# A change to a kernel

A Trainium2 kernel in raw Bass. Each change is traced through the code before it is run; then its result is given, and at the end why.

## The inputs

From the reference program:

~~~python
D_MODEL = 1024
BATCH = 1
SEQ = 128
DEPTH = 2
DEC_BATCH = 1
DEC_SEQ = 512
PAST_LEN = 128
GRID_W = 64
CONV_WIDTH = 256
NA_HEADS = 4
NA_HEAD_DIM = 64
NA_WIDTH = NA_HEADS * NA_HEAD_DIM
NA_KH = 8
NA_KW = 16
MLA_HEADS = 4
MLA_Q_LORA = 256
MLA_KV_LORA = 128
MLA_NOPE_DIM = 64
MLA_ROPE_DIM = 32
MLA_V_DIM = 64
MLA_WIDTH = MLA_HEADS * MLA_V_DIM
FN_GROUPS = 4
FN_GROUP_DIM = 64
FN_WIDTH = FN_GROUPS * FN_GROUP_DIM
MIX_WIDTH = CONV_WIDTH + NA_WIDTH + MLA_WIDTH + FN_WIDTH
PROJ_SIZES = (CONV_WIDTH, CONV_WIDTH, CONV_WIDTH, NA_WIDTH, NA_WIDTH, NA_WIDTH, MLA_Q_LORA, MLA_KV_LORA, MLA_ROPE_DIM, FN_WIDTH)
PROJ_WIDTH = sum(PROJ_SIZES)
N_EXPERTS = 16
N_EXPERT_GROUPS = 4
EXPERTS_PER_GROUP = N_EXPERTS // N_EXPERT_GROUPS
TOP_K = 2
EXPERT_FF = 256
ROPE_THETA = 10000.0
Q_BLOCK = 128
EPS = 1e-6
NEG_INF = -1e30
kernel_name = 'hybrid_flow_conv_na_mla_fnet_moe_step'
~~~

The reference program's inputs, by name, type and shape:

~~~text
x_prompt: float32 [1, 128, 1024]
x_sample: float32 [1, 512, 1024]
cache_na_k: float32 [1, 2, 4, 128, 64]
cache_na_v: float32 [1, 2, 4, 128, 64]
cache_mla_ckv: float32 [1, 2, 128, 128]
cache_mla_krope: float32 [1, 2, 128, 32]
c: float32 [1, 1024]
c_ctx: float32 [1024]
w_ada: float32 [2, 1024, 6144]
b_ada: float32 [2, 6144]
norm1: float32 [2, 1024]
norm2: float32 [2, 1024]
w_in: float32 [2, 1024, 2208]
conv_w: float32 [2, 3, 256]
na_rpb: float32 [2, 4, 15, 31]
mla_gq: float32 [2, 256]
mla_wq_up: float32 [2, 256, 384]
mla_gkv: float32 [2, 128]
mla_wkv_up: float32 [2, 128, 512]
w_fn: float32 [2, 256, 256]
w_out: float32 [2, 1024, 1024]
w_router: float32 [1024, 16]
b_router: float32 [16]
w1: float32 [2, 16, 1024, 256]
w3: float32 [2, 16, 1024, 256]
w2: float32 [2, 16, 256, 1024]
norm_f: float32 [1024]
~~~

## The kernel

This version passes the check below. Parts that the changes do not touch are left out, as marked.

~~~python
from contextlib import ExitStack
import numpy as np
import concourse.bass as bass
from concourse import mybir
F32 = mybir.dt.float32
I32 = mybir.dt.int32
ALU = mybir.AluOpType
ACT = mybir.ActivationFunctionType
AX = mybir.AxisListType
P = 128
DEPTH = 2
D = 1024
KD = D // P
N_LAT = 512
N_CTX = 128
N_TOK = N_LAT + N_CTX
GRID_W = 64
GRID_H = N_LAT // GRID_W
TL = N_LAT // P
TT = N_TOK // P
HEADS = 4
HD = 64
# ... lines 23 to 25 left out
QK = HD + ROPE
NE = 16
FF = 256
EPS = 1e-6
# ... lines 30 to 34 left out
SLOT = 2048
# ... lines 36 to 46 left out
        self.sem, self.per_layer = sem, per_layer
    def at(self, layer, n):
        return layer * self.per_layer + n
# ... lines 50 to 56 left out
    def add(self, key, banks=1, drains=1):
# ... lines 58 to 181 left out
def mixer_kernel(nc, A, O):
    plan = psum_plan()
    ctx = ExitStack()
    with ctx:
# ... lines 186 to 191 left out
        def view(at, *shape, parts=P, p0=0):
            n = int(np.prod(shape))
            v = arena[p0:p0 + parts, at:at + n]
            if len(shape) == 2:
                return v.rearrange("p (a b) -> p a b", a=shape[0])
            if len(shape) == 3:
                return v.rearrange("p (a b c) -> p a b c", a=shape[0], b=shape[1])
            return v
        def ints(name, *shape):
            return ctx.enter_context(nc.sbuf_tensor(name, [P, *shape], I32))
        x = view(cut(TT * D), TT, D)
        at_h = cut(KD * N_TOK)
        hT = view(at_h, KD, N_TOK)
# ... lines 205 to 211 stand in the diff
        h2T = view(at_y, KD, N_TOK)
        y_2nd = view(at_y, TT, D)
        at_ring = cut(RING * SLOT)
        slot = [view(at_ring + s * SLOT, SLOT) for s in range(RING)]
        def ring(s, *shape, slots=1):
            return view(at_ring + s * SLOT, *shape)
        ident = view(cut(P), P)
        before = view(cut(P), P)
# ... lines 220 to 228 left out
        minus_half = view(cut(1), 1)
# ... lines 230 to 236 left out
        mod_s = view(cut(2 * KD), 2, KD)
        mod_a = view(cut(2 * KD), 2, KD)
# ... lines 239 to 241 left out
        stat = view(cut(4 * TT), 4, TT)
        rstd = view(cut(4 * TT), 4, TT)
# ... lines 244 to 247 left out
        gates = view(cut(2 * TT), 2, TT)
        at_a = cut(HEADS * 768 + 2 * N_TOK)
# ... lines 250 to 258 left out
        at_c = cut(2720)
# ... lines 260 to 269 left out
        at_d = cut(HEADS * N_TOK + 2 * 768 + 9 * 256)
# ... lines 271 to 275 left out
        rows = view(at_d, 3, 2, D)
        at_g = cut(HEADS * 3 * 256)
        bias = view(at_g, HEADS, 3, 256)
# ... lines 279 to 300 left out
        q_up = view(at_c, 2, 384)
        tmp4 = view(cut(4 * 64), 4, 64)
        sq_junk = tmp4.rearrange("p a b -> p (a b)")
# ... lines 304 to 310 stand in the diff
            return view(r_at[0] - int(np.prod(shape)), *shape)
        r_log = rcut(N_TOK)
# ... lines 313 to 338 left out
        y_d = nc.dram_tensor("expert_out", (NE * P + P, D), F32, kind="Internal").ap()
# ... lines 340 to 344 left out
        def sem(name):
            return ctx.enter_context(nc.semaphore(name))
        def per_layer(name, n):
            return Signal(sem(name), n)
        psum_full = sem("psum_full")
# ... lines 350 to 375 left out
        mods_scaled = per_layer("mods_scaled", 1)
        mods_out = per_layer("mods_out", 16)
# ... lines 378 to 387 stand in the diff
        kv_squares = per_layer("kv_squares", 2 * TT)
        ckv_raw = per_layer("ckv_raw", TT)
# ... lines 390 to 413 left out
        y_first = sem("y_first")
        x_done = sem("x_done")
        cond_step = sem("cond_step")
        y_final = sem("y_final")
        y_out = sem("y_out")
        normf_in = sem("normf_in")
# ... lines 420 to 427 left out
        y_chain = sem("y_chain")
# ... lines 429 to 438 left out
        def wait(eng, sem, value):
            eng.wait_ge(sem, value)
            if eng is nc.gpsimd or eng is nc.sync:
                eng.sem_inc(passed, 1)
# ... lines 443 to 447 left out
        def place(l, key):
            _, b, banks, _ = plan.where[l, key]
            return ps[:, b * BANK:(b + banks) * BANK]
        def filled(eng, l, key):
            n, b, banks, _ = plan.where[l, key]
            wait(eng, psum_full, n)
            return ps[:, b * BANK:(b + banks) * BANK]
        copies = {}
        def bank_of(l, key):
            copies[l, key] = copies.get((l, key), 0) + 1
            return psum_copied[plan.where[l, key][1]]
# ... lines 459 to 482 left out
        def _(sp):
# ... lines 484 to 493 left out
            turns = sp.alloc_register("turns_loaded")
# ... lines 495 to 498 left out
            for l in range(DEPTH):
                for n, chunk in enumerate(CHUNKS):
# ... lines 501 to 523 left out
                    else:
                        dst = ring(s, 2, D)
                        src = A["w_out"][bass.ds(l, 1), i * 2 * P:(i + 1) * 2 * P, :]
                        src = src.rearrange("a (k p) n -> p (a k) n", p=P)
                    sp.dma_start(dst, src).then_inc(chunk_in[s].sem, 16)
                    if chunk == ("wT", 0):
                        sp.dma_start(view(at_a, 2 * TL * N_HALF), A["c_dft"]).then_inc(dft_in.sem, 16)
# ... lines 531 to 536 stand in the diff
                    used(sp, l, NCH - 6)
                    load_ahead(1)
                    used(sp, l, NCH - 5)
                    load_ahead(2)
                    filled(sp, l, ("mlO", 1, 0))
# ... lines 542 to 548 left out
                def load_up(e, b, ahead):
                    wait(sp, up_full, sp.snap(done, min_val=0, max_val=160) + ahead + 1)
# ... lines 551 to 554 left out
                def load_down(e, b, ahead):
                    wait(sp, dn_full, sp.snap(done, min_val=0, max_val=160) + ahead + 1)
                    sp.dma_start(ring(X2[b], 2, D), A["w2"][bass.ds(l, 1), bass.ds(e, 1), :, :]
                                 .rearrange("a b (k p) n -> p (a b k) n", p=P)).then_inc(x2_in[b], 16)
                def expert_rounds():
# ... lines 560 to 576 left out
                    with sp.Fori(1, n_rounds * (NE // 2) - 1):
                        rest_of_pair()
                        sp.reg_add(pair_up, pair, 2)
                        sp.reg_mod(pair_up, pair_up, NE)
                        load_up(sp.snap(pair_up, min_val=0, max_val=NE - 2), 0, 2)
                        load_down(sp.snap(pair, min_val=0, max_val=NE - 2) + 1, 1, 1)
                        sp.reg_mov(pair, pair_up)
                        sp.reg_add(done, done, 2)
                    rest_of_pair()
# ... lines 586 to 593 stand in the diff
        def _(pool):
            pool.memset(w_r, 0.0).then_inc(setup_done, 1)
            pool.memset(minus_half, -0.5)
            pool.memset(zeros, 0.0).then_inc(setup_done, 1)
            pool.wait_ge(setup_done, 2)
            pool.dma_start(w_r[:, :, 0:NE], A["w_router"].rearrange("(k p) e -> p k e", p=P)).then_inc(router_in, 16)
            pool.dma_start(y_d[NE * P:NE * P + P, :], zeros).then_inc(spare_zeroed, 16)
# ... lines 601 to 605 left out
            done = pool.alloc_register("experts_done_pool")
            turns = pool.alloc_register("turns_done_pool")
            pool.reg_mov(done, 0)
            pool.reg_mov(turns, 0)
            def inverse_root(n, i, t, root):
                pool.tensor_scalar(stat[:, i, t:t + 1], stat[:, i, t:t + 1], EPS, None, ALU.add).then_inc(eps_added, 1)
# ... lines 612 to 628 stand in the diff
                for r in range(GRID_H):
                    pool.dma_start(tab[:, r, OFF0:OFF0 + N_DC, :],
                                   A["rpb_t"][bass.ds(l, 1), :, :, GRID_H - 1 - r:2 * GRID_H - 1 - r]
                                   .rearrange("a h c k -> (a h) c k")).then_inc(tab_in.sem, 16)
                pool.dma_start(masks, A["c_masks"]).then_inc(bias_in.sem, 16)
                pool.dma_start(gq, A["gq_c"][bass.ds(l, 1)].rearrange("a p k -> (a p) k")).then_inc(small_in.sem, 16)
                pool.dma_start(gkv, row(A["mla_gkv"], 0, P, P)).then_inc(small_in.sem, 16)
                pool.dma_start(w_fn, A["w_fn"][bass.ds(l, 1)].rearrange("a (k p) n -> p (a k) n", p=P)).then_inc(small_in.sem, 16)
                pool.dma_start(wq_up, A["mla_wq_up"][bass.ds(l, 1)].rearrange("a (k p) n -> p (a k) n", p=P)).then_inc(small_in.sem, 16)
                pool.dma_start(wkv_up, A["mla_wkv_up"][bass.ds(l, 1)].rearrange("a p n -> (a p) n")).then_inc(small_in.sem, 16)
                pool.dma_start(ckvT[:, 512:640], A["ckv_t"][bass.ds(l, 1)].rearrange("a p n -> (a p) n")).then_inc(small_in.sem, 16)
# ... lines 640 to 647 left out
                for h in range(HEADS):
                    pool.dma_start(bias[:, h, :, :], bias_d[:, h].rearrange("c r k n -> c r (k n)")).then_inc(bias_in.sem, 16)
# ... lines 650 to 657 left out
                pool.dma_start(h_d.rearrange("(e r p) d -> p r e d", e=NE, r=ROUNDS)[:, 0],
                               view(at_d, D).unsqueeze(1).broadcast_to((P, NE, D))).then_inc(slots_zeroed.sem, 16)
                pool.dma_start(k_n[:, :, 512:640], A["nk_t"][bass.ds(l, 1)].rearrange("a p k n -> (a p) k n")).then_inc(kv_cache_in.sem, 16)
# ... lines 661 to 668 stand in the diff
                filled(pool, l, ("fnA", 1, 1))
                for h in range(HEADS):
                    pool.dma_start(k_m[64:96, h, 512:640], A["krope_t"][bass.ds(l, 1)].rearrange("a p n -> (a p) n")).then_inc(krope_in.sem, 16)
                copied(pool, l, ("pT", 5))
                for g in range(2):
                    pool.dma_start(b_ada2[:, g, :], ada_bias[:, 1 + g, :].unsqueeze(1).broadcast_to((4, 32, 512)))\
# ... lines 675 to 683 left out
                pool.dma_start(n2q[0:64, :], A["norm2"][bass.ds(l, 1)].rearrange("a (j n) -> (a j) n", j=2)
                               .unsqueeze(1).broadcast_to((2, 32, 512))).then_inc(n2q_in.sem, 16)
# ... lines 686 to 688 left out
                for u, (kind, h, t) in enumerate(UNITS[:SMALL]):
                    wait(pool, inv_ready.sem, inv_ready.at(l, u + 1))
                    pr = probs[:, u % 4, 0:WIDTH[kind]]
                    pool.tensor_scalar(pr, pr, rowinv[:, u % 4:u % 4 + 1], None, ALU.mult).then_inc(probs_ready.sem, 1)
# ... lines 693 to 696 left out
                filled(pool, l, ("nacO", 1, TL))
                for n, (g, half) in enumerate([(0, 0), (1, 0), (0, 1)]):
                    for c in range(2):
                        pool.dma_start(rows[:, n, c, :].rearrange("p (j n) -> p j n", j=2), mod_row(g, half, c))\
# ... lines 701 to 707 stand in the diff
                    pool.tensor_tensor(h2[:, t, :], h2[:, t, :], rows[:, 2, t // TL, :], ALU.add).then_inc(h2_ready.sem, 1)
                wait(pool, x_mixed.sem, x_mixed.at(l, TT))
                for c in range(2):
                    pool.dma_start(rows[:, 0, c, :].rearrange("p (j n) -> p j n", j=2), mod_row(1, 1, c))\
# ... lines 712 to 717 left out
                for t in range(TT):
                    for a in range(2):
                        pool.indirect_dma_start(
                            out=h_d, out_offset=bass.IndirectOffsetOnAxis(ap=pos_i[:, a * TT + t:a * TT + t + 1], axis=0),
                            in_=h2[:, t, :], in_offset=None).then_inc(scattered.sem, 16)
                wait(pool, routed.sem, routed.at(l, 1))
                wait(pool, scattered.sem, scattered.at(l, 16 * 2 * TT))
                def rounds():
                    n_rounds = pool.value_load(rounds_i[0:1, 0:1], min_val=1, max_val=5)
                    with pool.Fori(0, n_rounds) as r:
# ... lines 728 to 745 left out
                        for e in range(NE - 4, NE):
                            store(e, e % 2)
                        for b in range(2):
# ... lines 749 to 765 stand in the diff
            for s in (hsT_full, up_full, dn_full):
                pe.sem_inc(s, CREDIT)
            pe.sem_inc(ys_low, CREDIT)
# ... lines 769 to 775 stand in the diff
            for l in range(DEPTH):
                def modulation(out, g, ks):
                    for k in ks:
# ... lines 779 to 782 left out
                    ins.then_inc(psum_full, 1)
                if l == 0:
# ... lines 785 to 793 left out
                    pe.sem_inc(psum_full, 1)
# ... lines 795 to 798 left out
                    for i in range(4):
                        ins = tr(out[:, i * P:(i + 1) * P], mods[:, i * P:(i + 1) * P], ident)
                    ins.then_inc(psum_full, 1)
# ... lines 802 to 811 stand in the diff
                    for k in range(KD):
                        mm(out[:, 0:416], hT[:, k, t * P:(t + 1) * P], w_n[k // 2][:, k % 2, 0:416],
                           start=(k == 0), stop=(k == KD - 1))
                def narrow_high(t):
                    out = place(l, ("pN", t))
                    for k in range(KD):
# ... lines 818 to 824 stand in the diff
                    if t + 1 < TT:
                        columns_of(t + 1)
                    narrow_high(t)
                def wide(m):
# ... lines 829 to 832 left out
                    ins.then_inc(psum_full, 1)
                def fourier_columns(ch):
                    for cs in range(2):
# ... lines 836 to 839 left out
                        mm(out[:, N_HALF:N_F], nat[:, TL, lo:lo + P], dft_c[:, cs, :], start=True, stop=True)\
                            .then_inc(psum_full, 1)
                def fourier_rows(o):
# ... lines 843 to 847 left out
                    ins.then_inc(psum_full, 1)
# ... lines 849 to 1082 left out
                def rounds():
                    pe.wait_ge(routed.sem, routed.at(l, 1))
                    pe.sem_inc(passed, 1)
                    n_rounds = pe.value_load(rounds_i[0:1, 0:1], min_val=1, max_val=5)
                    with pe.Fori(0, n_rounds):
# ... lines 1088 to 1094 left out
                                tokens(base, 2 * i + 2 + b, b)
                                down(base, 2 * i + b, b)
                                up(base, 2 * i + 2 + b, b)
# ... lines 1098 to 1104 stand in the diff
            for n, (dst, src) in enumerate([(ident, A["c_ident"]), (before, A["c_before"]), (ones, A["c_ones"]),
                                            (chan, A["c_chan"]), (rope, A["c_rope"]), (b_r, A["b_router"]),
                                            (slot_base, A["c_slot"]), (count16, A["c_count"]),
                                            (count4, A["c_count"]), (limits, A["c_limits"]),
                                            (spare_row, A["c_spare"])]):
# ... lines 1110 to 1115 left out
            act.activation(c_exp, c_raw, ACT.Exp, scale=-1.0).then_inc(cond_exp, 1)
            act.wait_ge(x_in, 16 * TT)
            done = act.alloc_register("experts_done_act")
# ... lines 1119 to 1134 stand in the diff
                    for k in range(4, KD):
                        ins = act.activation(hT[:, k, t * P:(t + 1) * P], out[:, k * P:(k + 1) * P], ACT.Identity,
                                             scale=mod_a[:, c, k:k + 1], bias=mod_s[:, c, k:k + 1])
                    ins.then_inc(bank_of(l, ("hT", t)), 1)
                def narrow(t):
                    out = filled(act, l, ("pN", t))
                    act.wait_ge(kv_squares.sem, kv_squares.at(l, 2 * t))
                    act.activation(sq_junk, out[:, 512:768], ACT.Square, scale=256 ** -0.5,
                                   accum_out=stat[:, 1, t:t + 1]).then_inc(kv_squares.sem, 1)
                    act.activation(nat[:, t, :], out[:, 512:1024], ACT.Copy).then_inc(bank_of(l, ("pN", t)), 1)
                    act.wait_ge(ckv_raw.sem, ckv_raw.at(l, t + 1))
                    act.wait_ge(kv_squares.sem, kv_squares.at(l, 2 * t + 1))
                    act.activation(sq_junk[:, 0:P], ckv_n[:, t, :], ACT.Square, scale=P ** -0.5,
                                   accum_out=stat[:, 2, t:t + 1]).then_inc(kv_squares.sem, 1)
                def conv_gate(c):
# ... lines 1150 to 1152 left out
                    act.activation(c_sb, out[:, 0:N_TOK], ACT.Copy).then_inc(bank_of(l, ("pT", 3 * c)), 1)
                def query(p):
                    out = filled(act, l, ("pT", 6 + p))
                    act.activation(q_n[0:64, 2 * p, :], out[0:64, 0:N_TOK], ACT.Copy)
                    act.activation(q_n[64:128, 2 * p + 1, :], out[64:128, 0:N_TOK], ACT.Copy)\
                        .then_inc(bank_of(l, ("pT", 6 + p)), 1)
                def odd_part(o):
                    out = filled(act, l, ("fnY", o))
                    act.activation(odd_y[:, o, :], out[:, BANK:BANK + N_F], ACT.Copy).then_inc(odd_ready.sem, 1)
                def query_up(t):
                    out = filled(act, l, ("qup", t))
# ... lines 1164 to 1170 stand in the diff
                    narrow(t)
                conv_gate(0)
                act.wait_ge(small_in.sem, small_in.at(l, small_in.per_layer))
                for cs in range(2):
                    out = filled(act, l, ("fnw", cs))
                    act.activation(wf[:, cs, :, :], out[:, 0:512].rearrange("p (a b) -> p a b", a=2), ACT.Copy)\
                        .then_inc(bank_of(l, ("fnw", cs)), 1)
                act.wait_ge(bias_ready.sem, bias_ready.at(l, 1))
                for ch in range(2):
                    out = filled(act, l, ("fnA", ch, 1))
                    act.activation(dftT[:, 1, ch, :], out[:, 0:N_F], ACT.Copy).then_inc(bank_of(l, ("fnA", ch, 1)), 1)
                conv_gate(1)
                for kk in range(2):
                    out = filled(act, l, ("cqT", kk))
                    act.activation(cqT[:, kk, :], out[:, 0:N_TOK], ACT.Copy, scale=gq[:, kk:kk + 1])\
                        .then_inc(bank_of(l, ("cqT", kk)), 1)
# ... lines 1187 to 1189 left out
                ins.then_inc(bank_of(l, "krT"), 1)
                for p in range(2):
                    out = filled(act, l, ("kup", p))
                    act.activation(k_m[0:64, 2 * p, :], out[0:64, 0:768], ACT.Copy)
                    act.activation(k_m[0:64, 2 * p + 1, :], out[64:128, 0:768], ACT.Copy).then_inc(bank_of(l, ("kup", p)), 1)
# ... lines 1195 to 1209 left out
                for step in range(len(UNITS) + LEAD):
                    if step < len(UNITS):
# ... lines 1212 to 1215 left out
                        if kind == "na":
                            act.wait_ge(max_ready.sem, max_ready.at(l, u + 1))
                            act.activation(pr, pr, ACT.Exp, bias=negmax[:, u % 4:u % 4 + 1],
                                           accum_out=rowsum[:, u % 4:u % 4 + 1]).then_inc(exp_ready.sem, 1)
                        else:
                            act.wait_ge(max_ready.sem, max_ready.at(l, u + 1))
                            act.activation(pr, out[:, 0:WIDTH[kind]], ACT.Exp, bias=negmax[:, u % 4:u % 4 + 1],
                                           scale=(HD if kind == "nac" else QK) ** -0.5,
                                           accum_out=rowsum[:, u % 4:u % 4 + 1]).then_inc(bank_of(l, ("S", u)), 1)
# ... lines 1225 to 1239 left out
                for t in range(TT):
                    act.wait_ge(x_mixed.sem, x_mixed.at(l, t + 1))
                    act.wait_ge(squares2.sem, squares2.at(l, t))
                    act.activation(junk2, x[:, t, :], ACT.Square, scale=D ** -0.5,
                                   accum_out=stat[:, 3, t:t + 1]).then_inc(squares2.sem, 1)
# ... lines 1245 to 1265 left out
                def output(base, e, b):
# ... lines 1267 to 1269 left out
                    act.activation(ys[:, b, 512:1024], ps[:, lo + 512:lo + 1024], ACT.Copy).then_inc(ys_high, 1)
                def rounds():
                    act.wait_ge(routed.sem, routed.at(l, 1))
                    act.sem_inc(passed, 1)
                    n_rounds = act.value_load(rounds_i[0:1, 0:1], min_val=1, max_val=5)
                    with act.Fori(0, n_rounds):
# ... lines 1276 to 1287 left out
                        hidden(base, NE - 1, 1)
                        hidden_back(base, NE - 2, 0)
# ... lines 1290 to 1309 stand in the diff
            dve.wait_ge(cond_exp, 1)
            dve.tensor_scalar(c_exp, c_exp, 1.0, None, ALU.add).then_inc(cond_step, 1)
# ... lines 1312 to 1314 left out
            V(c_raw, c_raw, c_exp, ALU.mult).then_inc(cond_step, 1)
            dve.wait_ge(cond_step, 3)
            dve.tensor_copy(cond.rearrange("p k (c n) -> p k c n", c=2),
                            c_raw.unsqueeze(3).broadcast_to((P, KD, 2, 16))).then_inc(cond_ready, 1)
            done = dve.alloc_register("experts_done_dve")
            turns = dve.alloc_register("turns_done_dve")
# ... lines 1321 to 1327 stand in the diff
                    ins.then_inc(dve_chain.sem, 1)
                    dve.wait_ge(dve_chain.sem, links[0])
                def modulation_rows(l_in, l_of):
                    dve.wait_ge(ada_in.sem, ada_in.at(l_of, ada_in.per_layer))
                    V(mods, filled(dve, l_in, ("ada", l_of)), b_ada, ALU.add).then_inc(bank_of(l_in, ("ada", l_of)), 1)
                def modulation_columns(l_in, l_of):
                    out = filled(dve, l_in, ("modT", l_of)).rearrange("p (i q) -> p i q", i=4)
                    for c in range(2):
                        for v in range(2):
                            src = out[:, :, 64 * v + 16 * c:64 * v + 16 * c + 33:32].rearrange("p i j -> p j i")
                            dst = (mod_s, mod_a)[v][:, c, :].rearrange("p (j i) -> p j i", j=2)
                            if v:
                                ins = dve.scalar_tensor_tensor(out=dst, in0=src, scalar=1.0,
                                                               in1=n1c.rearrange("p (j i) -> p j i", j=2),
                                                               op0=ALU.add, op1=ALU.mult)
                            else:
                                ins = dve.tensor_copy(dst, src)
                    ins.then_inc(bank_of(l_in, ("modT", l_of)), 1)
                if l == 0:
                    modulation_rows(0, 0)
# ... lines 1348 to 1356 stand in the diff
                    for k in range(4):
                        ins = dve.tensor_scalar(hT[:, k, t * P:(t + 1) * P], out[:, k * P:(k + 1) * P],
                                                mod_a[:, c, k:k + 1], mod_s[:, c, k:k + 1], ALU.mult, ALU.add)
                    ins.then_inc(bank_of(l, ("hT", t)), 1)
                def narrow(t):
# ... lines 1362 to 1364 left out
                    dve.tensor_copy(kr[:, t, :], out[:, 384:416]).then_inc(bank_of(l, ("pN", t)), 1)
                def convolve(c):
# ... lines 1367 to 1369 left out
                    V(z_ctx[:, 1:129], out[:, N_LAT:N_TOK], c_sb[:, N_LAT:N_TOK], ALU.mult).then_inc(bank_of(l, ("pT", 3 * c + 1)), 1)
# ... lines 1371 to 1400 left out
                def even_part(ch):
                    out = filled(dve, l, ("fnA", ch, 0))
                    dve.tensor_copy(dftT[:, 0, ch, :], out[:, 0:N_F]).then_inc(bank_of(l, ("fnA", ch, 0)), 1)
                def both_halves(o):
# ... lines 1405 to 1413 left out
                    V(y_o[:, N_LAT:N_TOK], re[:, N_HALF:N_F], im[:, N_HALF:N_F], ALU.add).then_inc(bank_of(l, ("fnY", o)), 1)
                r4 = rope.rearrange("p c t (a f) -> p c t a f", a=2)
                def turned_query(t):
# ... lines 1417 to 1420 left out
                    if t < TL:
                        shape = (P, HEADS, 2, 8)
                        rotate(q.rearrange("p h (a x f) -> p h a x f", a=2, x=2), r4[:, 0, t].unsqueeze(1).broadcast_to(shape),
                               r4[:, 1, t].unsqueeze(1).broadcast_to(shape), (HEADS, 2, 8)).then_inc(q_up_ready.sem, 1)
                    else:
                        dve.tensor_copy(tmp4[:, 0, 0:1], tmp4[:, 1, 0:1]).then_inc(q_up_ready.sem, 1)
                def query_columns(t):
# ... lines 1428 to 1434 stand in the diff
                    narrow(t)
                dve.wait_ge(small_in.sem, small_in.at(l, small_in.per_layer))
                dve.wait_ge(const_in, 16 * 11)
                for t in range(TT):
                    dve.wait_ge(root_kv.sem, root_kv.at(l, t + 1))
                    dve.scalar_tensor_tensor(out=ckv_n[:, t, :], in0=ckv_n[:, t, :], scalar=rstd[:, 2, t:t + 1], in1=gkv,
                                             op0=ALU.mult, op1=ALU.mult).then_inc(ckv_ready.sem, 1)
# ... lines 1442 to 1454 left out
                dve.tensor_copy(ckvT[:, 640:768], out[:, N_LAT:N_TOK]).then_inc(bank_of(l, "ckT"), 1)
# ... lines 1456 to 1458 left out
                ins.then_inc(bank_of(l, "krT"), 1)
# ... lines 1460 to 1513 left out
                        dve.tensor_copy(dst, out[:, 0:N_LAT if kind == "mlO" else P]).then_inc(bank_of(l, key), 1)
# ... lines 1515 to 1625 left out
                def rows_of_round(turn):
                    dve.tensor_scalar(r_in, r_rel, float(P), None, ALU.is_lt).then_inc(back_chain, 1)
                    dve.scalar_tensor_tensor(out=r_at_row, in0=r_first_row.rearrange("p a t -> p (a t)"), scalar=float(P) / N_TOK,
                                             in1=r_rel, op0=ALU.mult, op1=ALU.add).then_inc(back_chain, 1)
                    dve.wait_ge(back_chain, turn * 5 + 2)
                    dve.scalar_tensor_tensor(out=r_in, in0=r_rel, scalar=0.0, in1=r_in,
                                             op0=ALU.is_ge, op1=ALU.mult).then_inc(back_chain, 1)
                    dve.wait_ge(back_chain, turn * 5 + 3)
                    dve.scalar_tensor_tensor(out=r_at_row, in0=r_at_row, scalar=spare_row, in1=r_in,
                                             op0=ALU.subtract, op1=ALU.mult).then_inc(back_chain, 1)
                    dve.tensor_scalar(r_rel, r_rel, float(P), None, ALU.subtract).then_inc(back_chain, 1)
                    dve.wait_ge(back_chain, turn * 5 + 5)
                    dve.tensor_scalar(back_i[:, :], r_at_row, spare_row, None, ALU.add).then_inc(back_ready, 1)
                def rounds():
                    n_rounds = dve.value_load(rounds_i[0:1, 0:1], min_val=1, max_val=5)
                    with dve.Fori(0, n_rounds):
                        base = dve.snap(done, min_val=0, max_val=160)
                        turn = dve.snap(turns, min_val=0, max_val=10)
# ... lines 1644 to 1652 left out
                            step(2 * i + 1, 1)
                            step(2 * i + 2, 0)
                        hidden(base, NE - 1, 1)
# ... lines 1656 to 1671 stand in the diff
                dve.sem_inc(passed, 1)
# ... lines 1673 to 1683 stand in the diff
    order = grid_order()
    c = {}
# ... lines 1686 to 1731 left out
    at = {"b": 0, "c": 256, "u": 512, "q": 768, "k": 1024}
# ... lines 1733 to 1752 left out
def kernel(**inputs):
# ... lines 1754 to 1756 left out
    arrays, A, O = {}, {}, {}
    for name, a in {**laid_out(inputs), **shape_constants()}.items():
        arrays[f"in_{name}"] = a
        A[name] = nc.dram_tensor(f"in_{name}", a.shape, mybir.dt.from_np(a.dtype), kind="ExternalInput").ap()
    for name, shape in OUTS.items():
        O[name] = nc.dram_tensor(f"out_{name}", shape, F32, kind="ExternalOutput").ap()
# ... lines 1763 to 1770 left out
~~~

## The check

Each version is built for the chip and then run in the instruction-level simulator with its race detector on. The run must end, and the outputs must be finite and agree with the reference within bounds. A version can fail by a data race, a semaphore race, a deadlock, NaN or inf, wrong values, a read of memory that it has not written, or a refusal by the build. The simulator fills memory that was never written with NaN and refuses most reads of bytes that still belong to an earlier tile.

## Change 1, to the kernel above

~~~diff
--- before.py
+++ after.py
@@ -205,7 +205,6 @@
         probsT = view(at_h, 2, 5, N_LAT)
         probsT_s = view(at_h, 4, 3, P)
         h2 = view(at_h, TT, D)
-        y_1st = view(at_h, TT, D)
         at_y = cut(KD * N_TOK)
         xn = view(at_y, TT, D)
         yT = view(at_y, KD, N_TOK)
@@ -304,7 +303,8 @@
         c_raw = view(at_g, KD, 2)
         c_exp = view(at_g + 2 * KD, KD, 2)
         zeros = view(at_g + D, D)
-        normf_row = view(at_c + D, D)
+        normf_row = view(at_a, D)
+        y_1st = [view(at_d + 2 * D + t * D, D) for t in range(TL)] + [view(at_a + SLOT, D)]
         r_at = [at_g]
         def rcut(*shape):
             r_at[0] += int(np.prod(shape))
@@ -378,10 +378,10 @@
         gate1_in = per_layer("gate1_in", 16 * 2)
         mod2_in = per_layer("mod2_in", 16 * 4)
         gate2_in = per_layer("gate2_in", 16 * 2)
-        squares = per_layer("squares", TT)
-        root_x, root_q, root_kv, root_mixed = (per_layer(n, TT) for n in ("root_x", "root_q", "root_kv", "root_mixed"))
+        head_squares, head_eps, head_root, head_rows = (sem(f"head_{n}") for n in ("squares", "eps", "root", "rows"))
+        head_columns, head_copied = sem("head_columns"), sem("head_copied")
+        root_q, root_kv, root_mixed = (per_layer(n, TT) for n in ("root_q", "root_kv", "root_mixed"))
         eps_added = sem("eps_added")
-        xn_ready = per_layer("xn_ready", TT)
         q_zeroed = per_layer("q_zeroed", 1)
         slots_zeroed = per_layer("slots_zeroed", 16)
         v_shifted = per_layer("v_shifted", 32)
@@ -531,6 +531,9 @@
                         sp.dma_start(view(at_a + 2 * TL * N_HALF, 2 * P), A["c_dft_ctx"]).then_inc(dft_in.sem, 16)
                 def load_ahead(k):
                     sp.dma_start(ahead[AHEAD_AT[k]], ada_rows(l + 1, k)).then_inc(ahead_in[k].sem, 16)
+                if l + 1 == DEPTH:
+                    filled(sp, l, ("mlO", 1, 0))
+                    sp.dma_start(normf_row, A["norm_f"].broadcast_to((P, D))).then_inc(normf_in, 16)
                 if l + 1 < DEPTH:
                     copied(sp, l, ("S", sum(kind == "na" for kind, _, _ in UNITS) - 1))
                     load_ahead(0)
@@ -586,8 +589,9 @@
                     load_down(NE - 1, 1, 1)
                     sp.reg_add(done, done, 2)
                 expert_rounds()
-            wait(sp, x_done, sp.snap(turns, min_val=2, max_val=10) * TT + (TT + 1))
-            sp.dma_start(normf_row, A["norm_f"].broadcast_to((P, D))).then_inc(normf_in, 16)
+            for t in range(TT):
+                wait(sp, y_final, sp.snap(turns, min_val=2, max_val=10) * TT + (t + 1))
+                sp.dma_start(O["y"][t * P:(t + 1) * P, :], h2[:, t, :]).then_inc(y_out, 16)
             wait(sp, y_out, 16 * TT)
             wait(sp, caches_out.sem, caches_out.at(DEPTH, 0))
         @block.gpsimd
@@ -612,17 +616,21 @@
                 pool.wait_ge(eps_added, n)
                 pool.sem_inc(passed, 1)
                 pool.tensor_tensor(rstd[:, i, t:t + 1], stat[:, i, t:t + 1], minus_half, ALU.pow).then_inc(root, 1)
+            def head_inverse_root(n, t):
+                wait(pool, head_squares, n)
+                pool.tensor_scalar(stat[:, 0, t:t + 1], stat[:, 0, t:t + 1], EPS, None, ALU.add).then_inc(head_eps, 1)
+                wait(pool, head_eps, n)
+                pool.tensor_tensor(rstd[:, 0, t:t + 1], stat[:, 0, t:t + 1], minus_half, ALU.pow).then_inc(head_root, 1)
             def modulation_inputs(l):
                 pool.dma_start(b_ada, A["b_ada_q"][l:l + 1].rearrange("a j (g n) -> (a j) g n", n=512)[:, 0, :]
                                .unsqueeze(1).broadcast_to((4, 32, 512))).then_inc(ada_in.sem, 16)
                 pool.dma_start(n1c, A["norm1_c"][l:l + 1].rearrange("a p k -> (a p) k")).then_inc(ada_in.sem, 16)
                 pool.dma_start(convw, A["conv_c"][l:l + 1].rearrange("a p c w -> (a p) c w")).then_inc(ada_in.sem, 16)
             modulation_inputs(0)
+            for t in range(TT):
+                head_inverse_root(t + 1, t)
             for l in range(DEPTH):
                 ada_bias = A["b_ada_q"][bass.ds(l, 1)].rearrange("a j (g n) -> (a j) g n", n=512)
-                for t in range(TT):
-                    wait(pool, squares.sem, squares.at(l, t + 1))
-                    inverse_root(l * 4 * TT + t + 1, 0, t, root_x.sem)
                 wait(pool, x_done, pool.snap(turns, min_val=0, max_val=10) * TT + (TT + 1))
                 def row(a, lo, n, parts):
                     return a[bass.ds(l, 1), lo:lo + n].broadcast_to((parts, n))
@@ -661,8 +669,8 @@
                 pool.dma_start(v_n[:, 5, :], A["nv_t"][bass.ds(l, 1)].rearrange("a p n -> (a p) n")).then_inc(kv_cache_in.sem, 16)
                 for t in range(TT):
                     wait(pool, kv_squares.sem, kv_squares.at(l, 2 * t + 2))
-                    inverse_root(l * 4 * TT + TT + 2 * t + 1, 1, t, root_q.sem)
-                    inverse_root(l * 4 * TT + TT + 2 * t + 2, 2, t, root_kv.sem)
+                    inverse_root(l * 3 * TT + 2 * t + 1, 1, t, root_q.sem)
+                    inverse_root(l * 3 * TT + 2 * t + 2, 2, t, root_kv.sem)
                 copied(pool, l, *[("pN", t) for t in range(TT)])
                 pool.dma_start(v_n[0:64, 6:9, :], v_n[64:128, 0:3, :]).then_inc(v_shifted.sem, 16)
                 pool.dma_start(v_n[64:128, 6:9, :], v_n[0:64, 1:4, :]).then_inc(v_shifted.sem, 16)
@@ -701,7 +709,7 @@
                             .then_inc((gate1_in if n == 0 else mod2_in).sem, 16)
                 for t in range(TT):
                     wait(pool, squares2.sem, squares2.at(l, t + 1))
-                    inverse_root(l * 4 * TT + 3 * TT + t + 1, 3, t, root_mixed.sem)
+                    inverse_root(l * 3 * TT + 2 * TT + t + 1, 3, t, root_mixed.sem)
                     wait(pool, h2_scaled.sem, h2_scaled.at(l, t + 1))
                     if t == 0:
                         wait(pool, mod2_in.sem, mod2_in.at(l, 64))
@@ -749,17 +757,16 @@
                             wait(pool, ys_out[b], base * 8 + NE * 8)
                         wait(pool, back_ready, pool.snap(turns, min_val=0, max_val=10) + 1)
                         for t in range(TT):
-                            for a, y_a in enumerate((y_1st, y_2nd)):
+                            for a, y_a in enumerate((y_1st[t], y_2nd[:, t, :])):
                                 pool.indirect_dma_start(
-                                    out=y_a[:, t, :], out_offset=None, in_=y_d,
+                                    out=y_a, out_offset=None, in_=y_d,
                                     in_offset=bass.IndirectOffsetOnAxis(ap=back_i[:, a * TT + t:a * TT + t + 1], axis=0))\
                                     .then_inc(yg_in[t], 16)
+                        for t in range(TT):
+                            head_inverse_root(pool.snap(turns, min_val=0, max_val=10) * TT + (TT + t + 1), t)
                         pool.reg_add(done, done, NE)
                         pool.reg_add(turns, turns, 1)
                 rounds()
-            for t in range(TT):
-                pool.wait_ge(squares.sem, squares.at(DEPTH, t + 1))
-                inverse_root(DEPTH * 4 * TT + t + 1, 0, t, root_x.sem)
         @block.tensor
         def _(pe):
             mm, tr = pe.matmul, pe.transpose
@@ -769,7 +776,9 @@
             pe.sem_inc(ys_high, CREDIT)
             pe.wait_ge(cond_ready, 1)
             done = pe.alloc_register("experts_done_pe")
+            turns = pe.alloc_register("turns_done_pe")
             pe.reg_mov(done, 0)
+            pe.reg_mov(turns, 0)
             def both(out, lhsT, rhs_of, k, n):
                 mm(out[:, 0:N_LAT], lhsT, rhs_of[:, 0:N_LAT], start=(k == 0), stop=(k == n - 1))
                 return mm(out[:, N_LAT:N_TOK], lhsT, rhs_of[:, N_LAT:N_TOK], start=(k == 0), stop=(k == n - 1))
@@ -802,10 +811,17 @@
                 w_n = []
                 def columns_of(t):
                     out = acquire(pe, l, ("hT", t))
-                    pe.wait_ge(xn_ready.sem, xn_ready.at(l, t + 1))
+                    pe.wait_ge(head_rows, pe.snap(turns, min_val=0, max_val=10) * TT + (t + 1))
                     for k in range(KD):
                         ins = tr(out[:, k * P:(k + 1) * P], xn[:, t, k * P:(k + 1) * P], ident)
                     ins.then_inc(psum_full, 1)
+                def first_columns(l, turn):
+                    out = place(l, ("hT", 0))
+                    pe.wait_ge(head_rows, turn * TT + 1)
+                    for k in range(KD):
+                        ins = tr(out[:, k * P:(k + 1) * P], xn[:, 0, k * P:(k + 1) * P], ident)
+                    ins.then_inc(head_columns, 1)
+                    pe.wait_ge(head_copied, turn * 2 + 2)
                 def narrow_low(t):
                     out = acquire(pe, l, ("pN", t))
                     copied(pe, l, ("hT", t))
@@ -818,7 +834,9 @@
                         ins = mm(out[:, 512:1024], hT[:, k, t * P:(t + 1) * P], w_n[k // 2][:, k % 2, 416:928],
                                  start=(k == 0), stop=(k == KD - 1))
                     ins.then_inc(psum_full, 1)
-                columns_of(0)
+                if l == 0:
+                    first_columns(0, 0)
+                pe.sem_inc(psum_full, 1)
                 w_n += [view(chunk_wait(pe, l, ("wN", c)), 2, 928) for c in range(4)]
                 for t in range(TT):
                     narrow_low(t)
@@ -1098,7 +1116,10 @@
                         for b in range(2):
                             hidden(base, NE - 2 + b, b)
                             down(base, NE - 2 + b, b)
+                        if l + 1 < DEPTH:
+                            first_columns(l + 1, pe.snap(turns, min_val=0, max_val=10) + 1)
                         pe.reg_add(done, done, NE)
+                        pe.reg_add(turns, turns, 1)
                 rounds()
         @block.scalar
         def _(act):
@@ -1119,16 +1140,24 @@
             turns = act.alloc_register("turns_done_act")
             act.reg_mov(done, 0)
             act.reg_mov(turns, 0)
-            def mean_square(n, t):
-                if n is not None:
-                    act.wait_ge(squares.sem, n)
+            def head_square(n, t):
+                act.wait_ge(head_squares, n) if n is not None else None
                 act.activation(junk, x[:, t, :], ACT.Square, scale=D ** -0.5,
-                               accum_out=stat[:, 0, t:t + 1]).then_inc(squares.sem, 1)
+                               accum_out=stat[:, 0, t:t + 1]).then_inc(head_squares, 1)
+            def first_columns(l, n):
+                act.wait_ge(head_columns, n)
+                out = place(l, ("hT", 0))
+                for k in range(4, KD):
+                    ins = act.activation(hT[:, k, 0:P], out[:, k * P:(k + 1) * P], ACT.Identity,
+                                         scale=mod_a[:, 0, k:k + 1], bias=mod_s[:, 0, k:k + 1])
+                ins.then_inc(head_copied, 1)
             for t in range(TT):
-                mean_square(t or None, t)
+                head_square(t or None, t)
             for l in range(DEPTH):
                 if l == 0:
                     copied(act, 0, ("modT", 0))
+                    first_columns(0, 1)
+                act.sem_inc(bank_of(l, ("hT", 0)), 1)
                 def columns(t):
                     out = filled(act, l, ("hT", t))
                     c = t // TL
@@ -1164,7 +1193,6 @@
                     act.wait_ge(root_q.sem, root_q.at(l, t + 1))
                     act.activation(q_up[:, t % 2, :], out[:, 0:384], ACT.Copy, scale=rstd[:, 1, t:t + 1])\
                         .then_inc(bank_of(l, ("qup", t)), 1)
-                columns(0)
                 for t in range(TT):
                     if t + 1 < TT:
                         columns(t + 1)
@@ -1290,20 +1318,25 @@
                         output(base, NE - 2, 0)
                         hidden_back(base, NE - 1, 1)
                         output(base, NE - 1, 1)
-                        for t in range(TT):
+                        turn = act.snap(turns, min_val=0, max_val=10)
+                        def weighted(t):
                             act.wait_ge(yg_in[t], base * 2 + 32)
-                            act.activation(y_1st[:, t, :], y_1st[:, t, :], ACT.Copy, scale=gates[:, 0, t:t + 1])\
-                                .then_inc(y_first, 1)
+                            act.activation(y_1st[t], y_1st[t], ACT.Copy, scale=gates[:, 0, t:t + 1]).then_inc(y_first, 1)
+                        def updated(t):
+                            act.wait_ge(x_done, turn * TT + (TT + t + 2))
+                            head_square(turn * TT + (TT + t), t)
+                        weighted(0)
+                        weighted(1)
+                        updated(0)
+                        if l + 1 < DEPTH:
+                            first_columns(l + 1, turn + 2)
+                        for t in range(2, TT):
+                            weighted(t)
+                            updated(t - 1)
+                        updated(TT - 1)
                         act.reg_add(done, done, NE)
                         act.reg_add(turns, turns, 1)
                 rounds()
-                updates = act.snap(turns, min_val=1, max_val=10) * TT
-                for t in range(TT):
-                    act.wait_ge(x_done, updates + (t + 2))
-                    mean_square(squares.at(l + 1, t), t)
-            for t in range(TT):
-                act.wait_ge(y_final, t + 1)
-                act.dma_start(O["y"][t * P:(t + 1) * P, :], h2[:, t, :]).then_inc(y_out, 16)
         @block.vector
         def _(dve):
             V = dve.tensor_tensor
@@ -1321,7 +1354,22 @@
             dve.reg_mov(done, 0)
             dve.reg_mov(turns, 0)
             dve.sem_inc(x_done, TT + 1)
+            dve.sem_inc(y_final, TT)
             links = [0]
+            def head_row(n, t):
+                dve.wait_ge(head_root, n)
+                dve.tensor_scalar(xn[:, t, :], x[:, t, :], rstd[:, 0, t:t + 1], None, ALU.mult).then_inc(head_rows, 1)
+            def last_row(n, t):
+                dve.wait_ge(head_root, n)
+                dve.scalar_tensor_tensor(out=h2[:, t, :], in0=x[:, t, :], scalar=rstd[:, 0, t:t + 1], in1=normf_row,
+                                         op0=ALU.mult, op1=ALU.mult).then_inc(y_final, 1)
+            def first_columns(l, n):
+                dve.wait_ge(head_columns, n)
+                out = place(l, ("hT", 0))
+                for k in range(4):
+                    ins = dve.tensor_scalar(hT[:, k, 0:P], out[:, k * P:(k + 1) * P],
+                                            mod_a[:, 0, k:k + 1], mod_s[:, 0, k:k + 1], ALU.mult, ALU.add)
+                ins.then_inc(head_copied, 1)
             for l in range(DEPTH):
                 def link(ins):
                     links[0] += 1
@@ -1348,9 +1396,11 @@
                     modulation_columns(0, 0)
                     copied(dve, 0, ("modT", 0))
                 dve.wait_ge(x_in, 16 * TT)
-                for t in range(TT):
-                    dve.wait_ge(root_x.sem, root_x.at(l, t + 1))
-                    dve.tensor_scalar(xn[:, t, :], x[:, t, :], rstd[:, 0, t:t + 1], None, ALU.mult).then_inc(xn_ready.sem, 1)
+                if l == 0:
+                    for t in range(TT):
+                        head_row(t + 1, t)
+                    first_columns(0, 1)
+                dve.sem_inc(bank_of(l, ("hT", 0)), 1)
                 def columns(t):
                     out = filled(dve, l, ("hT", t))
                     c = t // TL
@@ -1428,7 +1478,6 @@
                     out = filled(dve, l, ("qT", t))
                     dve.tensor_copy(q_m[0:QK, :, t * P:(t + 1) * P],
                                     out[0:QK, 0:512].rearrange("p (h n) -> p h n", h=HEADS)).then_inc(bank_of(l, ("qT", t)), 1)
-                columns(0)
                 for t in range(TT):
                     if t + 1 < TT:
                         columns(t + 1)
@@ -1656,16 +1705,33 @@
                         output(base, NE - 2, 0)
                         output(base, NE - 1, 1)
                         dve.wait_ge(gate2_in.sem, gate2_in.at(l, 32))
-                        for t in range(TT):
+                        def update(t):
                             y_t = y_2nd[:, t, :]
                             dve.wait_ge(yg_in[t], base * 2 + 32)
                             dve.wait_ge(y_first, turn * TT + (t + 1))
                             dve.scalar_tensor_tensor(out=y_t, in0=y_t, scalar=gates[:, 1, t:t + 1],
-                                                     in1=y_1st[:, t, :], op0=ALU.mult, op1=ALU.add).then_inc(y_chain, 1)
+                                                     in1=y_1st[t], op0=ALU.mult, op1=ALU.add).then_inc(y_chain, 1)
                             dve.wait_ge(y_chain, turn * (2 * TT) + (2 * t + 1))
                             V(y_t, y_t, rows[:, 0, t // TL, :], ALU.mult).then_inc(y_chain, 1)
                             dve.wait_ge(y_chain, turn * (2 * TT) + (2 * t + 2))
                             V(x[:, t, :], x[:, t, :], y_t, ALU.add).then_inc(x_done, 1)
+                        update(0)
+                        update(1)
+                        if l + 1 < DEPTH:
+                            head_row(turn * TT + (TT + 1), 0)
+                            first_columns(l + 1, turn + 2)
+                            for t in range(2, TT):
+                                update(t)
+                                head_row(turn * TT + (TT + t), t - 1)
+                            head_row(turn * TT + 2 * TT, TT - 1)
+                            dve.sem_inc(y_final, TT)
+                        else:
+                            dve.wait_ge(normf_in, 16)
+                            last_row(turn * TT + (TT + 1), 0)
+                            for t in range(2, TT):
+                                update(t)
+                                last_row(turn * TT + (TT + t), t - 1)
+                            last_row(turn * TT + 2 * TT, TT - 1)
                         dve.reg_add(done, done, NE)
                         dve.reg_add(turns, turns, 1)
                 dve.wait_ge(routed.sem, routed.at(l, 1))
@@ -1673,11 +1739,6 @@
                 rounds()
             assert links[0] == DVE_CHAIN * DEPTH, links[0]
             assert copies == plan.copies, {k: (copies.get(k), n) for k, n in plan.copies.items() if copies.get(k) != n}
-            dve.wait_ge(normf_in, 16)
-            for t in range(TT):
-                dve.wait_ge(root_x.sem, root_x.at(DEPTH, t + 1))
-                dve.scalar_tensor_tensor(out=h2[:, t, :], in0=x[:, t, :], scalar=rstd[:, 0, t:t + 1], in1=normf_row,
-                                         op0=ALU.mult, op1=ALU.mult).then_inc(y_final, 1)
 def grid_order():
     return np.arange(N_LAT).reshape(GRID_H, GRID_W).T.ravel()
 def shape_constants():
~~~

### Trace

1. Hunks in order.
- `y_1st` leaves `at_h`; tiles 0..3 move to `at_d+2D+t*D`, tile 4 to `at_a+SLOT`; `normf_row` moves to `at_a`.
- Semaphores: `squares`, `root_x`, `xn_ready` go; `head_squares/eps/root/rows/columns/copied` come.
- SP: `normf_row` load moves into the last layer after `("mlO",1,0)`; output stores of `h2` move to SP behind `y_final`.
- Pool: `head_inverse_root` in the prologue and in each round; `eps_added` counts change from 4·TT to 3·TT per layer; gathers use the new `y_1st`.
- PE: `turns` register, `first_columns`, a bare `psum_full` increment.
- ACT: `head_square`, `first_columns`, `weighted`/`updated`, bare increment of the `("hT",0)` bank.
- DVE: `head_row`, `last_row`, `first_columns`, `update`, `y_final` credit, bare bank increment.

2. Space of `y_1st`. `at_d` holds 4·640+2·768+9·256 = 6400 words. Tiles occupy 2048..6144, inside. `rows[:,0]` is 0..2048, read by `update`, and disjoint. `rows[:,1:3]` (2048..6144) feed `h2`, finished before the scatter that `wait(pool, scattered.sem...)` covers ahead of the gathers. `at_a` holds 3072+1280 = 4352; `normf_row` 0..1024 and `y_1st[4]` 2048..3072 fit and are disjoint. Other users of `at_a` and `at_d` in the expert phase, `ahead[...]` among them, are left out.

3. Head chain counts, TT=5. Prologue: ACT raises `head_squares` to 5, Pool waits 1..5, `head_root` reaches 5, `head_row(1..5)` brings `head_rows` to 5. Turn 0: `updated(t)` waits `x_done` ≥ 5+t+2; credit 6 plus update t gives 7+t, a match. `head_square(5+t)` makes 6+t; Pool waits `0*5+5+t+1` = 6+t; DVE waits `head_root` 6 for tile 0, `5+t` for tile t−1, 10 for tile 4. Turn 1 adds 5 throughout. Consistent. `eps_added`: layer 0 uses 1..10 then 11..15, layer 1 starts at 16.

4. `head_rows` for `columns_of` in layer 1: after n turns the count is 5n+t+1 for tile t, equal to `turns*TT+(t+1)`. `first_columns(l+1, turns+1)` at turn 0 waits 6. `head_columns`: prologue 1, turn 0 gives 2, ACT/DVE wait `turn+2` = 2. `head_copied`: prologue 2, turn 0 waits (0+1)·2+2 = 4. All match.

5. Deadlock? DVE: update 0, update 1, `head_row(…,0)`. This needs ACT weighted(0), weighted(1), updated(0), then Pool's root for tile 0. ACT then blocks on `head_columns`, which needs PE, which needs `head_rows` 6 from DVE; DVE has what it needs. Pool issues all gathers before its roots. Later tiles alternate: weighted(2), updated(1) needs update 1, done; DVE update(2), head_row(1). No cycle. In the last layer PE skips `first_columns` and so do ACT and DVE.

6. `y_final`: credit 5, plus 5 per turn in either branch, final 5·(N+1). SP waits `N*5+t+1`, which is tile t of the last turn. Apart from the credit, bare increments land only in layer 0 turns, below those thresholds. With several rounds in layer 1 `last_row` rewrites `h2[t]`; consecutive writes are linked through `y_chain` waits on later DVE instructions, and `h2` reads by the scatter precede the gathers. `normf_row` is written before `dve.wait_ge(normf_in,16)`.

7. `xn` aliases `y_2nd` (`xn = view(at_y, TT, D)`). `head_row` tile t writes the bytes that `V(x, x, y_t, add)` read; the chain `x_done` → ACT → Pool → `head_root` orders it. In a next round the Pool gather writes `y_2nd[t]` again. PE read `xn[0]` before its next round, and DVE wrote tiles 1..4 before its next `back_ready` increment. That increment is on a later DVE compute instruction, so it covers the earlier `head_row` writes; DVE's queue is in order and `back_chain` waits intervene. It applies only with more than one round.

8. PSUM banks of `first_columns`. PE writes `place(l,("hT",0))`, two banks, with no `acquire`. Prologue: the bank may have been used by `("ada",0)` or `("modT",0)`. `head_rows` ≥ 1 comes after `copied(dve,0,("modT",0))` on DVE, which follows `modulation_rows`, so earlier readers are done. In a round: the earlier readers are `output` on ACT and DVE. `head_rows` follows DVE `output`s, and through `head_squares` ACT's `output`s. Closed if completion is carried by those later increments. DVE reads k 0..3, columns 0..512, bank b; ACT reads k 4..7, bank b+1. No shared bank. PE waits `head_copied` before reusing them.

9. `hT[:,k,0:P]` writes alias `h2` at `at_h`; the scatter is complete before the gathers that precede them. Other readers of `h2` (transposes to `h2T`) precede routing. `y_1st` was moved out of `at_h`, so no clash. Does the expert phase use `at_h`? Those lines are left out. `mod_a`/`mod_s` for layer l+1 must be written before the rounds of layer l. The diff shows no `modulation_columns(l, l+1)` after `rounds()`: DVE's `rounds()` is followed directly by the asserts, so the write precedes the rounds. ACT's read is ordered through `x_done` and `head_columns`; DVE's through `y_chain` waits on its own later instructions.

10. The bare increments. `pe.sem_inc(psum_full,1)` replaces the transposes' increment. In layer 0, earlier PE instructions that increment `psum_full` on completion: are they complete? PE has just passed `head_copied`, which follows `head_columns` from later transposes, and matmuls complete in program order per the Trainium skill, "TensorE: Matmul & The Clock Gate". Layer 1 likewise follows a `head_copied` wait. `act.sem_inc(bank_of(...))` and `dve.sem_inc(...)` execute on the sequencer right after `first_columns` in layer 0, without waiting for the copies; the Trainium skill, "PSUM — Partial Sum Buffer", warns that a sequencer increment is not a completion signal. The waiter `copied(pe,l,("hT",0))` is PE, already ordered behind both copies by `head_copied`. Data are safe. Can these increments mix with in-flight increments on the same `psum_copied[b]`? In layer 0 the only earlier ones on any bank are `modT`, already waited by both engines, and `ada`, earlier on DVE. A wait for the earlier count met by a bare increment would need that earlier increment outstanding; the `copied` waits rule this out when `copied` covers it. In layer 1 the earlier increments lie before routing. The wait for count+2 needs both. The bank map and `copied` are left out.

11. `junk` in `head_square` inside rounds: its location is left out; it formerly ran after rounds. Its first write follows update 0, after all expert work of the round; an overlap with `y_1st`, `rows` or `normf_row` would race, and cannot be decided here. `stat[:,0,t]` rewritten next turn follows `x_done`, after DVE consumed `head_root`. The dropped `acquire` for `("hT",0)` is replaced by one `psum_full` increment, and `copies` still counts two.

12. Weighing. Counts close at every turn and no printed line shows a fault. Remaining risks, all possible rather than certain: `junk` or `ahead` overlapping the moved buffers, and the bare increments being flagged. The riskiest new access is PE's unacquired write to the `("hT",0)` banks, closed by `pe.wait_ge(head_rows, turn * TT + 1)` and `pe.wait_ge(head_copied, turn * 2 + 2)`. The forecast is a pass.

Verdict before the run: it passes the check (chance of passing: 57 in 100).

### Result

The version passed the check. It also gave the right result on a Trainium2 chip.

## Why change 1 passed

A near version deadlocked:

~~~text
DeadlockException: Deadlock detected!
simulate(): machine quiescent with 5 timeline(s) still parked — deadlock:
  The program has branches, so an instruction said to be still to come may never run.
  Core 0: SP is stuck at I-700 (EventSemaphore, just before kernel.py:594): y_final (Sem202) is 5 and must be >= 11. Everything found on this core that adds to it has run; DVE I-8220 (TensorScalarPtr, kernel.py:1363) is the last in program order.
  Core 0: DVE is stuck at I-8235 (EventSemaphore): barrier_Pool_Activation_PE_DVE_SP_release (Sem97) is 0 and must be >= 1. PL I-8240 (EventSemaphore) would add 4, but comes 1 instruction after I-8239, where PL is stuck.
[cut]
~~~

From that version to this one:

~~~diff
--- before.py
+++ after.py
@@ -1355,4 +1355,5 @@
             dve.reg_mov(turns, 0)
             dve.sem_inc(x_done, TT + 1)
+            dve.sem_inc(y_final, TT)
             links = [0]
             def head_row(n, t):
@@ -1724,4 +1725,5 @@
                                 head_row(turn * TT + (TT + t), t - 1)
                             head_row(turn * TT + 2 * TT, TT - 1)
+                            dve.sem_inc(y_final, TT)
                         else:
                             dve.wait_ge(normf_in, 16)
~~~

The easiest place to break is the new SP wait before each output store: `wait(sp, y_final, sp.snap(turns, min_val=2, max_val=10) * TT + (t + 1))`. The rule comes from the code. `turns` counts the rounds of both layers, but `last_row` raises `y_final` only in the last layer. The semaphore must therefore gain TT in every round, plus TT at the start. `dve.sem_inc(y_final, TT)` after `dve.sem_inc(x_done, TT + 1)` gives the credit, and the same line at the end of the `l + 1 < DEPTH` branch pays for each round of layer 0.

With TT = 5 and one round per layer, the count is 5, then 10, then 11 to 15 from `last_row`. SP waits for 2·5 + 1 = 11 up to 15, so each store follows its own row. With N rounds in all, the count stands at 5N before the last round's rows, so the bare increments cannot meet a store's wait alone (more than two rounds: not run, as far as the message shows).

The near version lacks both lines. Its five `last_row` increments are all that `y_final` receives, as the message says: "y_final (Sem202) is 5 and must be >= 11", with everything that adds to it already run. SP stays parked at I-700, and DVE waits at the barrier at I-8235.

The trace in hindsight. The forecast was right. Step 6 decided it: credit 5, plus 5 per round in either branch, against SP's `N*5+t+1`. That is the count the near version broke. On recount, every number holds. One sentence of step 11 is wrong: the bare `pe.sem_inc(psum_full, 1)` replaces the transposes' `ins.then_inc(psum_full, 1)`, as step 10 says, not the dropped `acquire`; `first_columns` takes its banks with `place` and is ordered by the `head_rows` and `head_copied` waits.

Steps 2, 8, 9, 10 and 11 rested partly on left-out lines: other users of `at_a`, `at_d` and `at_h`, the place of `junk` and `ahead`, the bank map and `copied`. Step 9 inferred from the end of DVE's code that `mod_a` and `mod_s` for the next layer are written before the rounds. The pass clears the overlap doubts and the bare `sem_inc` doubt for the rounds executed. The near version's threshold of 11 means two rounds in all, so step 7's case of several rounds in a layer is likely not run.

To carry over. When a wait threshold is computed from a loop counter that runs across all layers, check that every branch of the loop body taken in the trips that the threshold counts adds the same amount to that semaphore per trip, and that the starting credit makes the first and last thresholds land on the real producers' increments.
